# A change to a kernel

A Trainium2 kernel in raw Bass. Each change is traced through the code before it is run; then its result is given, and at the end why.

## The inputs

From the reference program:

~~~python
D_MODEL = 1024
BATCH = 1
SEQ = 256
DEPTH = 2
DEC_BATCH = 8
DEC_SEQ = 8
PAST_LEN = 2048
PAGE_SIZE = 128
PLE_DIM = 256
W_POOL = 512
POOL_WINDOWS = (2, 4, 8, 16)
N_POOL_GROUPS = 4
POOL_GROUP = W_POOL // N_POOL_GROUPS
POOL_BUF = max(POOL_WINDOWS) - 1
W_SCONV = 512
SCONV_K = 3
W_CCONV = 512
CCONV_K = 31
D_FF = 2816
N_BRANCH = 3
IN_COLS = W_POOL + 3 * W_SCONV + 2 * W_CCONV + N_BRANCH * D_MODEL
EPS = 1e-6
kernel_name = "hybrid_pool_shortconv_conformer_decoder_step"
~~~

The reference program's inputs, by name, type and shape:

~~~text
x_prompt: float32 [1, 256, 1024]
x_sample: float32 [8, 8, 1024]
p_prompt: float32 [2, 1, 256, 256]
p_sample: float32 [2, 8, 8, 256]
state_pool: float32 [2, 8, 15, 512]
state_sconv: float32 [2, 8, 2, 512]
state_cconv: float32 [2, 8, 30, 512]
g_f1_pre: float32 [2, 1024]
w_f1_gate: float32 [2, 1024, 2816]
w_f1_up: float32 [2, 1024, 2816]
w_f1_down: float32 [2, 2816, 1024]
g_f1_post: float32 [2, 1024]
g_mix_pre: float32 [2, 1024]
w_in: float32 [2, 1024, 6144]
pool_w: float32 [2, 4, 128, 128]
pool_scale: float32 [2, 512]
w_pool_out: float32 [2, 512, 1024]
sc_conv: float32 [2, 3, 512]
w_sc_out: float32 [2, 512, 1024]
cf_conv: float32 [2, 31, 512]
cf_conv_b: float32 [2, 512]
cf_ln_g: float32 [2, 512]
cf_ln_b: float32 [2, 512]
w_cf_out: float32 [2, 512, 1024]
w_o: float32 [2, 1024, 1024]
g_mix_post: float32 [2, 1024]
g_f2_pre: float32 [2, 1024]
w_f2_gate: float32 [2, 1024, 2816]
w_f2_up: float32 [2, 1024, 2816]
w_f2_down: float32 [2, 2816, 1024]
g_f2_post: float32 [2, 1024]
g_ple_pre: float32 [2, 1024]
w_ple_gate: float32 [2, 1024, 1024]
w_ple_proj: float32 [2, 256, 1024]
g_ple_post: float32 [2, 1024]
g_final: float32 [1024]
~~~

## The kernel

This version passes the check below. Parts that the changes do not touch are left out, as marked.

~~~python
from contextlib import ExitStack
import concourse.bass as bass
from concourse import mybir
F32 = mybir.dt.float32
F32R = mybir.dt.float32r
ALU = mybir.AluOpType
ACT = mybir.ActivationFunctionType
P = 128
DEPTH = 2
D = 1024
DFF = 2816
W = 512
PLE = 256
SEQ, NSEQ, SLEN = 256, 8, 8
T = SEQ + NSEQ * SLEN
TPAD = 384
DT, FT, WT, PT = D // P, DFF // P, W // P, PLE // P
EPS = 1e-6
CK, SK, WMAX = 31, 3, 16
CH, SH, AH = CK - 1, SK - 1, WMAX - 1
def padded(h):
    return h + SEQ + NSEQ * (h + SLEN)
PHASES = [("f1_up", FT // 2, DT), ("f1_dn", DT // 2, FT // 2),
          ("glu", 2, DT), ("short", 2, DT), ("pool", 1, DT), ("bgate", 1, DT),
          ("gate0", 2, DT), ("out0", 1, 2 * WT), ("gate1", 2, DT), ("out1", 1, 2 * WT),
          ("gate2", 2, DT), ("out2", 1, 2 * WT), ("wo", 2, DT),
          ("f2_up", FT // 2, DT), ("f2_dn", DT // 2, FT // 2),
          ("pg", 2, DT)]
PAIRS = {n: p for n, p, _ in PHASES}
HALF = {n: t * P for n, _, t in PHASES}
PAIR0 = {n: sum(p for _, p, _ in PHASES[:i]) for i, (n, _, _) in enumerate(PHASES)}
NPAIR = sum(PAIRS.values())
NHALF = 4 * NPAIR
HMAX = max(HALF.values())
_MOVED = [("f1_up", 4 * PAIRS["f1_up"]), ("glu", 8), ("short", 8), ("pool", 4), ("bgate", 4),
          ("gate0", 8), ("out0", 8), ("gate1", 6), ("poolw", 4), ("gate1b", 2), ("out1", 8),
          ("gate2", 8), ("out2", 8), ("f2_up", 4 * PAIRS["f2_up"]), ("pg", 8)]
MOVED0 = {n: sum(k for _, k in _MOVED[:i]) for i, (n, _) in enumerate(_MOVED)}
NMOVED = sum(k for _, k in _MOVED)
_SQ = [("post1", DT), ("pre1", DT), ("ln", WT), ("post2", DT), ("pre2", DT),
       ("post3", DT), ("pre3", DT), ("post4", DT), ("pre4", DT)]
SQ0 = {n: sum(k for _, k in _SQ[:i]) for i, (n, _) in enumerate(_SQ)}
NSQ = sum(k for _, k in _SQ)
STAT = {n: i for i, (n, _) in enumerate(_SQ)}
NSTAT = len(_SQ)
X0 = {"b1": 0, "m": DT, "b2": 2 * DT, "b3": 3 * DT, "b4": 4 * DT}
NX = 5 * DT
XH0 = {"b1": 0, "m": DT - 1, "b2": 2 * DT - 1, "b3": 3 * DT - 2, "b4": 4 * DT - 3}
NXH = 5 * DT - 4
SIG0 = {"f1": 0, "glu": FT, "gate0": FT + WT, "gate1": FT + WT + DT, "gate2": FT + WT + 2 * DT,
        "f2": FT + WT + 3 * DT, "pg": 2 * FT + WT + 3 * DT}
NSIG = 2 * FT + WT + 4 * DT
TAPS = [(k, t) for k in range(CK) for t in (0, 1)]
TAPS[12:12] = [(0, 3)]
TAPS += [(k, 2) for k in range(CK)]
TAP_AT = {u: i for i, u in enumerate(TAPS)}
NTAP = 2 * len(TAPS)
RING3 = 4
_COLS = [("g_f1_post", DT), ("g_mix_pre", DT), ("g_mix_post", DT), ("g_f2_pre", DT), ("g_f2_post", DT),
         ("g_ple_pre", DT), ("g_ple_post", DT), ("g_next", DT), ("pool_scale", WT), ("cf_conv_b", WT),
         ("cf_ln_g", WT), ("cf_ln_b", WT), ("sc_conv", SK * WT), ("cf_conv", CK * WT)]
COL = {n: sum(k for _, k in _COLS[:i]) for i, (n, _) in enumerate(_COLS)}
NCOL = sum(k for _, k in _COLS)
FIRST_G = DEPTH * NCOL
COUNTS = FIRST_G + DT
NPAR = COUNTS + WT * AH
HISTORY = [WT * NSEQ * k for k in (CH, SH, AH)]
STATES = [WT * (NSEQ + 1) * k for k in (CH, SH, AH)]
def trunk(nc, x, par, side, early, w_proj, streams, y, states):
    with ExitStack() as ctx:
        def sb(name, cols, dt=F32, where=ctx):
            return where.enter_context(nc.sbuf_tensor(name, [P, *cols], dt))
        def sem(name):
            return ctx.enter_context(nc.semaphore(name))
# ... lines 75 to 116 left out
        ps = ctx.enter_context(nc.psum_tensor("ps", [P, 8, 512], F32))
        STATB = 7
        bc = ps[:, STATB, 64:64 + T]
        FIRST_BANKS = (4, 5, 6, 3)
        PROJ = DT * PT * P
# ... lines 122 to 124 left out
        PROJ_BANKS = (4, 5, 6, 3, 2, 0, 1, 3)
        PROJ_DVE = 3
        POOLW_OUT = (ps[:, 5, 0:T], ps[:, 6, 0:T], bc, ps[:, 0, 0:T])
        LONG_SUM = (ps[:, 4, 0:T], ps[:, 5, 0:T], ps[:, 4, 0:T])
        SHORT_SUM = ps[:, 6, 0:T]
# ... lines 130 to 141 left out
        squared = sem("squared")
        f_out = sem("f_out")
        summed = sem("summed")
        stat_full = sem("stat_full")
# ... lines 146 to 196 left out
        def v_half(L, ph, pair, j):
            return L * NHALF + 4 * (PAIR0[ph] + pair) + j + 1
        def v_moved(L, ph, n):
            return L * NMOVED + MOVED0[ph] + n + 5
        def v_sq(L, name, m):
            return L * NSQ + (m + 1 if name is None else DT + SQ0[name] + m + 1)
        def v_f(L, n, m):
            return (L * 3 + n) * DT + m + 3
        def v_stat(L, name):
            return L * NSTAT + (1 if name is None else STAT[name] + 2)
        def v_x(L, b, m):
            return DT + L * NX + X0[b] + m + 1
        def v_xhi(L, b, m):
            return DT + L * NXH + XH0[b] + m + (1 if b == "m" else 0)
        def x_over_proj(L, m):
            return L * DT + min(DT, 2 * (((m + 1) * T - 1) // (2 * PT * P) + 1))
        def v_sig(L, name, m):
            return L * NSIG + SIG0[name] + m + 1
        def prompt(t):
            return t[:, 0:SEQ]
        def sample(t):
            return t[:, SEQ:T].rearrange("p (s t) -> p s t", t=SLEN)
        def pad_prompt(t, hist_rows, at):
            return t[:, at:at + SEQ]
        def pad_sample(t, hist_rows, at, n=SLEN):
            return t[:, hist_rows + SEQ:].rearrange("p (s w) -> p s w", w=hist_rows + SLEN)[:, :, at:at + n]
        def part(i, buf, hist_rows, tile, at):
            row = buf[:, tile, :]
            return pad_sample(row, hist_rows, at) if i else pad_prompt(row, hist_rows, at)
        def tok(i, row):
            return sample(row) if i else prompt(row)
        STEP = [ga[:, 0, :], ga[:, 1, :], gb[:, 0, :], gb[:, 1, :]]
        CHASE_SQ = [bg[:, i, :] for i in range(WT)] + [cc[:, i, :] for i in range(WT)]
        END_SQ = [ssq[:, :]] + CHASE_SQ[1:]
        ENDB = 2
        TAILED = ("post1", "post2", "post4")
        @block.sync
        def _(sp):
            def load_x(c):
                k = slice(c * (DT // 2), (c + 1) * (DT // 2))
                sp.dma_start(h[:, k, :], x.rearrange("p (k t) -> p k t", t=T)[:, k, :]).then_inc(x_in[c], 16)
            def load_first(halves, signal):
                n = HALF["f1_up"]
                src = streams["f1_up"][halves[0] // 2, :, :].rearrange("p (h n) -> p h n", h=2)
                at = halves[0] % 2
                sp.dma_start(raw[:, halves[0]:halves[-1] + 1, 0:n], src[:, at:at + len(halves), :]).then_inc(signal, 16)
            def load_pair(L, ph, pair):
                src = streams[ph]
                for s in range(2):
                    sp.wait_ge(w_lo, L * NHALF + 4 * (PAIR0[ph] + pair) + 2 * s + 2)
                    row = (L * PAIRS[ph] + pair) * 2 + s
                    sp.dma_start(raw[:, 2 * s:2 * s + 2, 0:HALF[ph]],
                                 src[bass.ds(row, 1), :, :].rearrange("a p (h n) -> (a p) h n", h=2)
                                 ).then_inc(raw_in[s], 16)
# ... lines 251 to 260 left out
                sp.sem_inc(tick, 1)
                sp.wait_ge(pw_split, L * 2 + 2)
                sp.dma_start(hist[:, 0:PT * T + WT * P], early[bass.ds(L, 1), :, :].rearrange("a p n -> (a p) n")).then_inc(early_in, 16)
                for ph, n, _ in PHASES:
                    if ph == "f1_dn":
                        sp.wait_ge(pw_split, L * 2 + 4)
                        sp.dma_start(hist[:, 0:sum(HISTORY)],
                                     side[bass.ds(L, 1), :, :].rearrange("a p n -> (a p) n")).then_inc(side_in, 16)
                    if ph == "f2_dn":
                        sp.wait_ge(moved, v_moved(L, "out2", DT - 1))
                        sp.dma_start(proj_raw, w_proj[bass.ds(L, 1), :, :].rearrange("a p n -> (a p) n")).then_inc(proj_in, 16)
                    if n > 2:
                        with sp.Fori(1 if ph == "f1_up" else 0, n) as i:
                            load_pair(L, ph, i)
                    else:
                        for i in range(n):
                            load_pair(L, ph, i)
                if L + 1 < DEPTH:
                    load_pair(L + 1, "f1_up", 0)
            for c in (0, 2):
                sp.wait_ge(y_ready, 2 * c + 2)
                sp.dma_start(y[:, 2 * c * T:(2 * c + 2) * T],
                             f[:, 2 * c:2 * c + 2, :].rearrange("p k t -> p (k t)")).then_inc(stored, 16)
            sp.wait_ge(stored, 16 * (DEPTH + 1 + 4))
        @block.tensor
        def _(pe):
            WARM_SIG, WARM_ROOT, WARM_X = 6, 3, 9
            def products(out, w, n, rhs_hi, rhs_lo, start, stop):
                whi, wlo = w_hi_sb[:, w, n:n + P], w_lo_sb[:, w, n:n + P]
                pe.matmul(out, whi, rhs_hi, start=start, stop=False, skip_group_check=True)
                pe.matmul(out, whi, rhs_lo, start=False, stop=False, skip_group_check=True)
                return pe.matmul(out, wlo, rhs_hi, start=False, stop=stop, skip_group_check=True)
            def wait_half(L, ph, pair, j):
                pe.wait_ge(w_lo, v_half(L, ph, pair, j) + 4)
            def pair_of_x(L, ph, pair, moved0, between={}, stat=None, banks_free=False, xl=None, inside={}):
                for j in range(4):
                    wait_half(L, ph, pair, j)
                    if j < 3 and banks_free:
                        pass
                    else:
                        pe.wait_ge(moved, moved0 + j - 4)
                    for k in range(DT):
                        if xl is not None and j == 0:
                            pe.wait_ge(x_ready, xl + k + 1)
                        if (j, k) in inside:
                            inside[j, k](L, stat)
                        mm = products(ps[:, j, 0:T], j, k * P, x_hi[:, k, :], x_lo[:, k, :], k == 0, k == DT - 1)
                    mm.then_inc(halves_done, 1)
                    if j in between:
                        between[j](L, stat)
            def first_pair(L, ph, xl, new_hi):
                def wait_hi(k):
                    n, at, b = new_hi
                    if k == 0:
                        pe.wait_ge(x0_hi, at * 4 + n + 1)
                    else:
                        pe.wait_ge(xhi_ready, v_xhi(at, b, k))
                def with_hi(j, k):
                    w = slice(k * P, (k + 1) * P)
                    out = ps[:, FIRST_BANKS[j], 0:T]
                    pe.matmul(out, w_hi_sb[:, j, w], x_hi[:, k, :], start=k == 0, stop=False, skip_group_check=True)
                    pe.matmul(out, w_lo_sb[:, j, w], x_hi[:, k, :], start=False, stop=False, skip_group_check=True)
                def with_lo(j, k):
                    return pe.matmul(ps[:, FIRST_BANKS[j], 0:T], w_hi_sb[:, j, k * P:(k + 1) * P], x_lo[:, k, :],
                                     start=False, stop=k == DT - 1, skip_group_check=True)
                for j in range(3):
                    wait_half(L, ph, 0, j)
                for k in range(DT):
                    wait_hi(k)
                    for j in range(3):
                        with_hi(j, k)
                    pe.wait_ge(x_ready, xl + k + 1)
                    for j in range(3):
                        mm = with_lo(j, k)
                        if k == DT - 1:
                            mm.then_inc(halves_done, 1)
                wait_half(L, ph, 0, 3)
                if ph == "pg":
                    pe.wait_ge(proj_act, (L + 1) * (DT - PROJ_DVE))
                for k in range(DT):
                    mm = products(ps[:, FIRST_BANKS[3], 0:T], 3, k * P, x_hi[:, k, :], x_lo[:, k, :], k == 0, k == DT - 1)
                mm.then_inc(halves_done, 1)
            def keep_warm(n, cols=T):
                for _ in range(n):
                    pe.matmul(ps[:, FIRST_BANKS[2], 0:cols], pw_hi[:, 0:P], p_hi[:, 0:cols], start=True, stop=True)
            def sums(L, name):
                n = WT if name == "ln" else DT
                tailed = name in TAILED
                pe.wait_ge(summed, v_sq(L, name, n - 1))
                for t in range(3):
                    mm = pe.matmul(ps[:, STATB, t:t + 1], ssq[:, t * P:(t + 1) * P], ones[:, 0:1], start=t == 0,
                                   stop=not tailed, skip_group_check=True)
                if tailed:
                    if name == "post4":
                        keep_warm(WARM_ROOT)
                    pe.wait_ge(squared, v_sq(L, name, n - 1))
                    for t in range(3):
                        n = min(P, T - t * P)
                        mm = pe.matmul(ps[0:n, STATB, t:t + 1], sq[:, 1, t * P:t * P + n], ones[:, 0:1], start=False,
                                       stop=True, skip_group_check=True)
                mm.then_inc(stat_full, 1)
            def spread(L, name):
                pe.wait_ge(rinv_ready, v_stat(L, name))
                for t in range(3):
                    n = min(P, T - t * P)
                    mm = pe.matmul(ps[:, STATB, 64 + t * P:64 + t * P + n], rinv[:, t:t + 1].broadcast_to([P, P]),
                                   ident[:, 0:n], start=True, stop=True)
                mm.then_inc(bc_full, 1)
            def down(L, ph, banks_left, which, n):
                with pe.Fori(0, PAIRS[ph]) as i:
                    pe.wait_ge(moved, banks_left)
                    for j in range(4):
                        g, c = j % 2, j // 2
                        wait_half(L, ph, i, j)
                        if c == 0:
                            pe.wait_ge(f_out, v_f(L, n, 2 * i + g - 2))
                        pe.wait_ge(mid_ready, L * 2 * FT + which * FT + 2 + (c + 1) * (FT // 2))
                        for k in range(FT // 2):
                            m = c * (FT // 2) + k
                            mm = products(ps[:, g, 0:T], j, k * P, mid_hi[:, m, :], mid_lo[:, m, :], m == 0, m == FT - 1)
                        mm.then_inc(halves_done, 1)
            def narrow(L, ph, kt, rhs_hi, rhs_lo):
                for j in range(4):
                    wait_half(L, ph, 0, j)
                    for c in range(2):
                        q = 2 * j + c
                        pe.wait_ge(moved, v_moved(L, ph, q) - 4)
                        for k in range(kt):
                            mm = products(ps[:, q % 4, 0:T], j, k * 2 * P + c * P, rhs_hi[:, k, :], rhs_lo[:, k, :],
                                          k == 0, k == kt - 1)
                    mm.then_inc(halves_done, 1)
            def very_first_pair():
                for j in range(4):
                    wait_half(0, "f1_up", 0, j)
                    for k in range(DT):
                        if j == 0:
                            pe.wait_ge(x_ready, k + 1)
                        if j == 3 and k == DT // 2:
                            sums(0, None)
                        mm = products(ps[:, FIRST_BANKS[j], 0:T], j, k * P, x_hi[:, k, :], x_lo[:, k, :], k == 0, k == DT - 1)
                    mm.then_inc(halves_done, 1)
            def last_sums():
                for m in range(DT):
                    if m:
                        keep_warm(1)
                    pe.wait_ge(squared, v_sq(DEPTH, None, m))
                    for t in range(3):
                        n = min(P, (T if m else TPAD) - t * P)
                        mm = pe.matmul(ps[0:n, ENDB, t:t + 1], END_SQ[m][:, t * P:t * P + n], ones[:, 0:1],
                                       start=m == 0 and t == 0, stop=m == DT - 1, skip_group_check=True)
                mm.then_inc(stat_full, 1)
            pe.wait_ge(const_ready, 6)
            for L in range(DEPTH):
# ... lines 414 to 425 left out
                keep_warm(WARM_X, T // 2)
                first_pair(L, "glu", v_x(L, "b1", -1), (0, L, "b1"))
                pair_of_x(L, "glu", 1, v_moved(L, "glu", 4), stat="pre1", banks_free=True, inside={(0, 5): sums, (1, 2): spread})
                for ph in ("short", "pool", "bgate", "gate0"):
                    for i in range(PAIRS[ph]):
# ... lines 431 to 434 left out
                def pool_products(L, _):
                    pe.wait_ge(pw_split, L * 2 + 4)
                    for g in range(WT):
                        pe.wait_ge(pm_ready, L * WT + g + 1)
                        if g == 3:
                            pe.wait_ge(moved, v_moved(L, "gate1", 4))
                        out = POOLW_OUT[g]
                        whi, wlo = pw_hi[:, g * P:(g + 1) * P], pw_lo[:, g * P:(g + 1) * P]
                        pe.matmul(out, whi, y1_hi[:, g, :], start=True, stop=False)
                        pe.matmul(out, whi, y1_lo[:, g, :], start=False, stop=False)
                        pe.matmul(out, wlo, y1_hi[:, g, :], start=False, stop=True).then_inc(poolw_done, 1)
# ... lines 446 to 456 left out
                for j in range(4):
                    wait_half(L, "wo", 1, j)
                    pe.wait_ge(f_out, v_f(L, 1, j))
                    for k in range(DT):
                        mm = products(ps[:, j, 0:T], j, k * P, x_hi[:, k, :], x_lo[:, k, :], k == 0, k == DT - 1)
# ... lines 462 to 464 left out
                spread(L, "post2")
                keep_warm(WARM_X, T // 2)
                first_pair(L, "f2_up", v_x(L, "b2", -1), (1, L, "b2"))
                pair_of_x(L, "f2_up", 1, v_moved(L, "f2_up", 4), stat="pre2", banks_free=True, inside={(0, 5): sums, (1, 2): spread})
                with pe.Fori(2, PAIRS["f2_up"]) as i:
                    pair_of_x(L, "f2_up", i, v_moved(L, "f2_up", 4 * i))
                down(L, "f2_dn", v_moved(L, "f2_up", 4 * PAIRS["f2_up"] - 3), 1, 2)
                def project(q):
                    if q == 5:
                        pe.wait_ge(f_out, v_f(L, 2, DT - 1))
                    if q == DT - 1:
                        pe.wait_ge(proj_act, L * (DT - PROJ_DVE) + 1)
                    for k in range(PT):
                        c = (2 * PT * (q // 2) + 2 * k + q % 2) * P
                        ph, pl = p_hi[:, k * T:(k + 1) * T], p_lo[:, k * T:(k + 1) * T]
                        out = ps[:, PROJ_BANKS[q], 0:T]
                        pe.matmul(out, proj_hi[:, c:c + P], ph, start=k == 0, stop=False)
                        pe.matmul(out, proj_hi[:, c:c + P], pl, start=False, stop=False)
                        mm = pe.matmul(out, proj_lo[:, c:c + P], ph, start=False, stop=k == PT - 1)
                    mm.then_inc(proj_done, 1)
                pe.wait_ge(proj_split, L + 1)
                for q in (0, 1):
                    project(q)
                sums(L, "post3")
                project(2)
                spread(L, "post3")
                for q in range(3, DT):
                    project(q)
                pe.wait_ge(proj_dve, L * PROJ_DVE + PROJ_DVE)
                first_pair(L, "pg", v_x(L, "b3", -1), (2, L, "b3"))
                pair_of_x(L, "pg", 1, v_moved(L, "pg", 4), stat="pre3", banks_free=True, inside={(0, 1): sums, (0, 5): spread})
                keep_warm(WARM_SIG)
                sums(L, "post4")
                keep_warm(WARM_ROOT)
                spread(L, "post4")
                keep_warm(WARM_X, T // 2)
            last_sums()
            spread(DEPTH, None)
        @block.scalar
        def _(act):
            def split(L, ph, pair, j):
                if j % 2 == 0:
                    act.wait_ge(raw_in[j // 2], (L * NPAIR + PAIR0[ph] + pair + 1) * 16)
                act.wait_ge(halves_done, v_half(L, ph, pair, j))
                n = HALF[ph]
                act.activation(w_hi_sb[:, j, 0:n], raw[:, j, 0:n], ACT.Copy).then_inc(w_hi, 1)
            def square(src, L, name, m, par):
                act.wait_ge(summed, v_sq(L, name, m - 2))
                act.activation(sq[:, par, :], src, ACT.Square).then_inc(squared, 1)
            def finish_root(L, name):
                act.wait_ge(stat_full, v_stat(L, name))
                twice = 4.0 if name in ("post1", "post3") else 1.0
                width = W if name == "ln" else D
                e = eps[:, 1:2] if twice == 4.0 else eps[:, 0:1]
                act.activation(root[:, :], ps[:, ENDB if L == DEPTH else STATB, 0:3], ACT.Sqrt, bias=e, scale=twice / width).then_inc(root_ready, 1)
            def keep_rb(L, name):
                act.wait_ge(bc_full, v_stat(L, name))
                act.activation(rb[:, :], bc, ACT.Copy).then_inc(rb_ready, 1)
            def output(src, L, name, m, par, gain):
                square(src, L, name, m, par)
                act.activation(f[:, bass.ds(m, 1), :] if not isinstance(m, int) else f[:, m, :], src, ACT.Copy,
                               scale=cur[:, bass.ds(COL[gain] + m, 1)] if not isinstance(m, int)
                               else cur[:, COL[gain] + m:COL[gain] + m + 1]).then_inc(f_out, 1)
            def last_output(src, L, name, m, par, gain, nxt):
                square(src, L, name, m, par)
                act.activation(f[:, m, :], src, ACT.Copy, scale=cur[:, COL[gain] + m:COL[gain] + m + 1]).then_inc(f_out, 1)
                finish_root(L, name)
                split(*nxt, 3)
            def keep_product(L, q):
                act.wait_ge(proj_done, L * DT + q + 1)
                act.activation(gate[:, q, :], ps[:, PROJ_BANKS[q], 0:T], ACT.Copy).then_inc(proj_act, 1)
            def chase(L, n, pre, gain):
                if n == 2:
                    keep_product(L, 3)
                    keep_product(L, 4)
                for m in range(1, DT + 1):
                    if m < DT:
                        act.wait_ge(h_ready, L * 4 * DT + n * DT + m + 1)
                        if n == 2:
                            act.wait_ge(proj_done, x_over_proj(L, m))
                        act.activation(x_hi[:, m, :], h[:, m, :], ACT.Copy,
                                       scale=cur[:, COL[gain] + m:COL[gain] + m + 1]).then_inc(xhi_ready, 1)
                    else:
                        act.wait_ge(h_ready, L * 4 * DT + n * DT + m)
                    act.activation(CHASE_SQ[m - 1], h[:, m - 1, :], ACT.Square).then_inc(squared, 1)
                    if n == 2 and m + 4 < DT:
                        keep_product(L, m + 4)
            def keep_norm(L, pre, ph):
                for j in range(3):
                    split(L, ph, 1, j)
                finish_root(L, pre)
                act.preload_act_table(ACT.Sigmoid)
                keep_rb(L, pre)
                split(L, ph, 1, 3)
            def sigmoid(out, src, L, ph, n):
                act.wait_ge(moved, v_moved(L, ph, n))
                act.activation(out, src, ACT.Sigmoid).then_inc(sig, 1)
            def up_step(L, ph, nxt, pair, prev_pair, split_from=0):
                for j in range(4):
                    if j >= split_from:
                        split(L, nxt, pair, j)
                    if j % 2 == 1:
                        sigmoid(sg[:, j // 2, :], ga[:, j // 2, :], L, ph, 4 * prev_pair + j - 1)
            def down_step(L, ph, nxt, pair, prev_pair, name, gain, last=False):
                for j in range(4):
                    if j >= 2:
                        act.wait_ge(halves_done, v_half(L, ph, prev_pair, j) + 4)
                        if j == 3 and last:
                            last_output(ps[:, 1, 0:T], L, name, DT - 1, 1, gain, (L, nxt, pair))
                            break
                        output(ps[:, j % 2, 0:T], L, name, 2 * prev_pair + j % 2, j % 2, gain)
                    split(L, nxt, pair, j)
            def ffn(L, up, dn, after, name, gain):
                up_step(L, up, up, 1, 0, split_from=4)
                if up == "f1_up":
                    act.wait_ge(early_in, L * 16 + 16)
                    act.activation(p_hi[:, :], p_raw, ACT.Copy).then_inc(pw_hi_ready, 1)
                    act.activation(pw_hi[:, :], pw_raw, ACT.Copy).then_inc(pw_hi_ready, 1)
                with act.Fori(2, PAIRS[up]) as i:
                    up_step(L, up, up, i, i - 1)
                up_step(L, up, dn, 0, PAIRS[up] - 1)
                if up == "f2_up":
                    act.wait_ge(proj_in, L * 16 + 16)
                    act.wait_ge(halves_done, v_half(L, up, PAIRS[up] - 1, 3) + 4)
                    act.activation(proj_hi, proj_raw, ACT.Copy).then_inc(proj_hi_ready, 1)
                act.preload_act_table(ACT.Sqrt)
                with act.Fori(1, PAIRS[dn]) as i:
                    down_step(L, dn, dn, i, i - 1, name, gain)
                down_step(L, dn, after, 0, PAIRS[dn] - 1, name, gain, last=True)
            tap_of_3 = iter(range(1, CK))
            def product3(L):
                k = next(tap_of_3, None)
                if k is None:
                    return
                if k == 1:
                    act.wait_ge(hist_in, L * 6 + 2)
# ... lines 601 to 607 left out
            def gates(L, ph, group, name, m0, nxt, pair):
                for j in range(4):
                    split(L, nxt, pair, j)
                    sigmoid(gate[:, m0 + j, :], ga[:, j % 2, :], L, group, j)
                    product3(L)
# ... lines 613 to 634 left out
            for L in range(DEPTH):
# ... lines 636 to 638 left out
                act.wait_ge(par_ready, L + 1)
                ffn(L, "f1_up", "f1_dn", "glu", "post1", "g_f1_post")
                chase(L, 0, "pre1", "g_mix_pre")
                keep_norm(L, "pre1", "glu")
                for pair in range(2):
                    nxt = [("glu", 1), ("short", 0)][pair]
                    for j in range(4):
                        if pair:
                            split(L, nxt[0], nxt[1], j)
                        if j % 2 == 1:
                            act.wait_ge(moved, v_moved(L, "glu", 4 * pair + j))
                            act.activation(sg[:, j // 2, :], gb[:, j // 2, :], ACT.Sigmoid).then_inc(sig, 1)
                for nxt in (("short", 1), ("pool", 0), ("bgate", 0), ("gate0", 0)):
# ... lines 652 to 676 left out
                for j in range(4):
# ... lines 678 to 683 left out
                    if j == 2:
                        act.preload_act_table(ACT.Sqrt)
                        finish_root(L, "ln")
                        act.preload_act_table(ACT.Sigmoid)
                for t in range(WT):
# ... lines 689 to 706 left out
                split(L, "wo", 0, 3)
                for pair, nxt in ((0, ("wo", 1)), (1, ("f2_up", 0))):
                    for j in range(4):
                        act.wait_ge(halves_done, v_half(L, "wo", pair, j) + 4)
                        if pair == 1 and j == 3:
                            last_output(ps[:, 3, 0:T], L, "post2", DT - 1, 1, "g_mix_post", (L, "f2_up", 0))
                            break
                        output(ps[:, j, 0:T], L, "post2", 4 * pair + j, j % 2, "g_mix_post")
                        split(L, *nxt, j)
                chase(L, 1, "pre2", "g_f2_pre")
                keep_norm(L, "pre2", "f2_up")
                act.wait_ge(staged, L * 6 + 6)
                act.dma_start(states[bass.ds(L, 1), :, :].rearrange("a p n -> (a p) n"), hist[:, :]).then_inc(stored, 16)
                ffn(L, "f2_up", "f2_dn", "pg", "post3", "g_f2_post")
                chase(L, 2, "pre3", "g_ple_pre")
                keep_norm(L, "pre3", "pg")
# ... lines 723 to 730 left out
                act.preload_act_table(ACT.Sqrt)
                finish_root(L, "post4")
                if nxt_layer:
                    split(*nxt_layer, 3)
                if nxt_layer:
                    chase(L, 3, "pre4", "g_next")
            for m in range(DT):
                act.wait_ge(h_ready, DEPTH * 4 * DT - DT + m + 1)
                act.activation(END_SQ[m][:, 0:T], h[:, m, :], ACT.Square).then_inc(squared, 1)
            finish_root(DEPTH, None)
            for c in (1, 3):
                act.wait_ge(y_ready, 2 * c + 2)
                act.dma_start(y[:, 2 * c * T:(2 * c + 2) * T],
                              f[:, 2 * c:2 * c + 2, :].rearrange("p k t -> p (k t)")).then_inc(stored, 16)
            act.wait_ge(stored, 16 * (DEPTH + 1 + 4))
        @block.vector
        def _(dve):
            def split(L, ph, pair, j):
                dve.wait_ge(w_hi, v_half(L, ph, pair, j))
                n = HALF[ph]
                dve.tensor_tensor(w_lo_sb[:, j, 0:n], raw[:, j, 0:n], w_hi_sb[:, j, 0:n].bitcast(F32),
                                  ALU.subtract).then_inc(w_lo, 1)
            def add_square(L, name, m, par, src=None):
                dve.wait_ge(squared, v_sq(L, name, m))
                first = isinstance(m, int) and m == 0
                src = sq[:, par, :] if src is None else src
                ends = name in TAILED and isinstance(m, int) and m == DT - 2
                if first:
                    dve.tensor_copy(ssq[:, 0:T], src).then_inc(summed, 1)
                else:
                    dve.wait_ge(summed, v_sq(L, name, m - 1))
                    dve.tensor_tensor(ssq[:, 0:T], ssq[:, 0:T], src, ALU.add).then_inc(summed, 2 if ends else 1)
            def invert(L, name):
                dve.wait_ge(root_ready, v_stat(L, name))
                dve.reciprocal(rinv[:, :], root[:, :]).then_inc(rinv_ready, 1)
            def keep_product(L, q):
                dve.wait_ge(proj_done, L * DT + q + 1)
                dve.tensor_copy(gate[:, q, :], ps[:, PROJ_BANKS[q], 0:T]).then_inc(proj_dve, 1)
            def ple_h(i):
                c = COL["g_ple_post"] + i
                dve.scalar_tensor_tensor(h[:, i, :], STEP[i % len(STEP)], cur[:, c:c + 1], h[:, i, :], ALU.mult, ALU.add).then_inc(h_ready, 1)
            def boundary(L, n, b, post, pre, gain, nxt):
                g = COL[gain]
                before = L * 4 * DT + n * DT
                def step(i):
                    if i >= len(STEP):
                        dve.wait_ge(h_ready, before + i - len(STEP) + 1)
                    if i == DT - 1 and n < 3:
                        dve.wait_ge(f_out, v_f(L, n, i))
                    dve.tensor_tensor(STEP[i % len(STEP)], (f if n < 3 else gate)[:, i, :], bc, ALU.mult).then_inc(step_t, 1)
                def new_h(i):
                    dve.wait_ge(step_t, before + i + 1)
                    if n < 3:
                        dve.tensor_tensor(h[:, i, :], h[:, i, :], STEP[i % len(STEP)], ALU.add).then_inc(h_ready, 1)
                    else:
                        ple_h(i)
                def x_low(m):
                    if m == 0:
                        dve.wait_ge(x0_hi, L * 4 + n + 1)
                    else:
                        dve.wait_ge(xhi_ready, v_xhi(L, b, m))
                    dve.scalar_tensor_tensor(x_lo[:, m, :], h[:, m, :], cur[:, g + m:g + m + 1],
                                             x_hi[:, m, :].bitcast(F32), ALU.mult, ALU.subtract).then_inc(x_ready, 1)
                if n == 2:
                    keep_product(L, 0)
                    keep_product(L, 1)
                if n == 3:
                    split(*nxt, 1)
                invert(L, post)
                if n == 2:
                    keep_product(L, 2)
                if n == 3:
                    split(*nxt, 2)
                dve.wait_ge(bc_full, v_stat(L, post))
                if n < 3:
                    dve.wait_ge(f_out, v_f(L, n, DT - 2))
                step(0)
                new_h(0)
                dve.wait_ge(h_ready, before + 1)
                if n == 2:
                    dve.wait_ge(proj_done, x_over_proj(L, 0))
                dve.tensor_scalar(x_hi[:, 0, :], h[:, 0, :], cur[:, g:g + 1], None, ALU.mult).then_inc(x0_hi, 1)
                step(1)
                x_low(0)
                new_h(1)
                for i in range(2, DT):
                    step(i)
                    new_h(i)
                    x_low(i - 1)
                x_low(DT - 1)
                split(*nxt, 3)
                for m in range(DT):
                    if m == DT // 2:
                        split(nxt[0], nxt[1], 1, 0)
                    add_square(L, pre, m, None, CHASE_SQ[m])
            def keep_norm(L, n, pre, ph):
                split(L, ph, 1, 1)
                invert(L, pre)
                split(L, ph, 1, 2)
                dve.wait_ge(rb_ready, L * 4 + n + 1)
            def move(out, bank):
                dve.tensor_tensor(out, ps[:, bank, 0:T], rb[:, :], ALU.mult).then_inc(moved, 1)
            def up_step(L, ph, which, nxt, pair, prev_pair, banks, split_from=0):
                for j in range(4):
                    g = j // 2
                    dve.wait_ge(halves_done, v_half(L, ph, prev_pair, j) + 4)
                    if j % 2 == 0:
                        dve.wait_ge(mid_ready, L * 2 * FT + which * FT + 2 * prev_pair + g + 1)
                    move((ga, gb)[j % 2][:, g, :], banks[j])
                    if j >= split_from:
                        split(L, nxt, pair, j)
            def down_step(L, nxt, pair, prev_pair, name, last=False):
                for j in range(4):
                    if j == 2 or j == 3 and not (last and name in TAILED):
                        add_square(L, name, 2 * prev_pair + j % 2, j % 2)
                    if j < 3 or not last:
                        split(L, nxt, pair, j)
            def ffn(L, up, dn, after, which, name):
                up_step(L, up, which, up, 1, 0, FIRST_BANKS, split_from=3)
                if up == "f1_up":
                    dve.wait_ge(pw_hi_ready, L * 2 + 2)
                    dve.tensor_tensor(p_lo[:, :], p_raw, p_hi[:, :].bitcast(F32), ALU.subtract).then_inc(pw_split, 1)
                    dve.tensor_tensor(pw_lo[:, :], pw_raw, pw_hi[:, :].bitcast(F32), ALU.subtract).then_inc(pw_split, 1)
                with dve.Fori(2, PAIRS[up]) as i:
                    up_step(L, up, which, up, i, i - 1, range(4))
                up_step(L, up, which, dn, 0, PAIRS[up] - 1, range(4))
                if up == "f2_up":
                    dve.wait_ge(proj_hi_ready, L + 1)
                    dve.tensor_tensor(proj_lo, proj_raw, proj_hi.bitcast(F32), ALU.subtract).then_inc(proj_split, 1)
                down_step(L, dn, 1, 0, name)
                with dve.Fori(2, PAIRS[dn]) as i:
                    down_step(L, dn, i, i - 1, name)
                down_step(L, after, 0, PAIRS[dn] - 1, name, last=True)
            def gate_step(L, ph, group, pair, nxt, sname, m0, banks=range(4), taps=(), short=False):
                for j in range(4):
                    dve.wait_ge(halves_done, v_half(L, ph, pair, j) + 4)
                    dve.wait_ge(sig, v_sig(L, sname, m0 + j - 2))
                    move(ga[:, j % 2, :], banks[j])
                    split(L, *nxt, j)
                    if short:
                        short_gate(L, j)
                    if j < len(taps):
                        long_taps(L, taps[j])
            todo = iter(TAPS)
            def long_taps(L, n):
                for _ in range(n):
                    k, t = next(todo)
                    c = COL["cf_conv"] + k * WT + t
                    if k == 0:
                        dve.wait_ge(glu_ready, L * WT + t + 1)
                    row = cc[:, t, :]
                    for i in range(2):
                        src = part(i, cbuf, CH, t, k)
                        before = tok(i, row if t == 3 else LONG_SUM[t])
                        dst = tok(i, row) if k == CK - 1 else before
                        if k == 0:
# ... lines 887 to 908 left out
            def short_gate(L, t):
                dve.wait_ge(c3, L * NC3 + 2 * SK * (t + 1))
                dve.wait_ge(moved, v_moved(L, "bgate", t))
                dve.tensor_tensor(f[:, t, :], f[:, t, :], bg[:, t, :], ALU.mult).then_inc(c3, 1)
# ... lines 913 to 929 left out
            for L in range(DEPTH):
# ... lines 931 to 937 left out
                keep_norm(L, 0, None, "f1_up")
                ffn(L, "f1_up", "f1_dn", "glu", 0, "post1")
                boundary(L, 0, "b1", "post1", "pre1", "g_mix_pre", (L, "glu", 0))
                keep_norm(L, 1, "pre1", "glu")
                for n, (ph, pair, nxt) in enumerate([("glu", 0, ("glu", 1)), ("glu", 1, ("short", 0)),
                                                     ("short", 0, ("short", 1)), ("short", 1, ("pool", 0))]):
                    for j in range(4):
# ... lines 945 to 1004 left out
                def x_of_sum(m):
                    dve.wait_ge(xhi_ready, v_xhi(L, "m", m))
                    dve.tensor_tensor(x_lo[:, m, :], f[:, m, :], x_hi[:, m, :].bitcast(F32), ALU.subtract).then_inc(x_ready, 1)
# ... lines 1008 to 1040 left out
                add_branch(2, ("wo", 0), True)
                for pair, nxt in ((0, ("wo", 1)), (1, ("f2_up", 0))):
                    for j in range(4):
                        if pair == 0 or j < 3:
                            add_square(L, "post2", 4 * pair + j, j % 2)
                            split(L, *nxt, j)
                boundary(L, 1, "b2", "post2", "pre2", "g_f2_pre", (L, "f2_up", 0))
                keep_norm(L, 2, "pre2", "f2_up")
                ffn(L, "f2_up", "f2_dn", "pg", 1, "post3")
                boundary(L, 2, "b3", "post3", "pre3", "g_ple_pre", (L, "pg", 0))
                keep_norm(L, 3, "pre3", "pg")
                def embed(m):
                    dve.wait_ge(sig, v_sig(L, "pg", m))
                    dve.tensor_tensor(gate[:, m, :], gate[:, m, :], sg[:, m % RING3, :], ALU.mult).then_inc(ple_out, 1)
# ... lines 1055 to 1093 left out
        def _(pool):
            def wait_alone(s, value):
                pool.wait_ge(s, value)
                pool.sem_inc(tick, 1)
# ... lines 1098 to 1111 left out
            NPS = sum(g + 1 + 3 + 1 + 1 for g in range(WT))
            steps = [sum(k + 1 + 5 for k in range(g)) for g in range(WT)]
            tap_of_3 = iter(range(1, CK))
            def add3(L, n=1):
                for _ in range(n):
                    k = next(tap_of_3)
                    pool.wait_ge(prod3, L * (CK - 1) + k)
                    if k == 1:
                        pool.wait_ge(tap, L * NTAP + 2 * TAP_AT[0, 3] + 2)
                    else:
                        pool.wait_ge(tap3, L * (CK - 1) + k - 1)
                    pool.tensor_tensor(cc[:, 3, :], cc[:, 3, :], sg[:, k % RING3, :], ALU.add).then_inc(tap3, 1)
            def pooling(L, g):
                n = L * NPS + steps[g]
                w, wide = 2 << g, padded(AH)
                src, s = abuf[:, g, :], 0
                pool.wait_ge(moved, v_moved(L, "pool", g))
                for k in range(g + 1):
                    a, d = 2 * (1 << k) - 1, 1 << k
                    dst = win[:, k % 2, :]
                    pool.tensor_tensor(dst[:, a:wide], src[:, a:wide], src[:, a - d:wide - d], ALU.add).then_inc(pstep, 1)
                    s += 1
                    if k:
# ... lines 1135 to 1140 left out
                wait_alone(pstep, n + s)
                pool.tensor_scalar(src[:, AH:wide], src[:, AH:wide], 1.0 / w, None, ALU.mult).then_inc(pstep, 1)
                s += 1
                pool.wait_ge(pstep, n + s)
# ... lines 1145 to 1158 left out
            pool.memset(gb[:, 1, :], 0.0).then_inc(stored, 16)
            pool.memset(sg[:, 1, :], 0.0).then_inc(f_out, 2)
            pool.memset(sg[:, 0, :], 0.0).then_inc(pw_split, 2)
            pool.wait_ge(const_ready, 4)
# ... lines 1163 to 1166 left out
            for L in range(DEPTH):
# ... lines 1168 to 1180 left out
                for t in range(WT):
                    pool.wait_ge(sig, v_sig(L, "glu", t))
                    for view in (0, 1):
                        dst = pad_sample(cbuf[:, t, :], CH, CH) if view else pad_prompt(cbuf[:, t, :], CH, CH)
# ... lines 1185 to 1219 left out
                def add_branch(b):
                    for m in range(DT):
                        pool.wait_ge(moved, v_moved(L, f"out{b}", m))
                        if b == 2:
                            pool.wait_ge(added, L * 2 * DT + m + 1)
                        pool.tensor_tensor(f[:, m, :], f[:, m, :], gb[:, m % 2, :], ALU.add).then_inc(added, 1)
# ... lines 1226 to 1239 left out
                add_branch(2)
                with pool.Fori(0, PAIRS["f2_up"]) as i:
                    hidden(L, "f2_up", 1, i)
def _tiles(w, rows, cols):
    w = w.reshape(*w.shape[:-2], rows, P, cols, P)
    return w.swapaxes(-3, -2)
def _slots(halves):
    import numpy as np
    d, n, t = halves.shape[:3]
    a = halves.reshape(d, n // 2, 2, t, P, P).transpose(0, 1, 4, 2, 3, 5)
    return np.ascontiguousarray(a.reshape(d * (n // 2), P, 2 * t * P))
def _layout(i):
    import numpy as np
# ... lines 1253 to 1264 left out
    gate = lambda n: z[:, 6 * WT + n * DT:6 * WT + (n + 1) * DT]
    st["glu"], st["short"] = _slots(pairs(blk(4), blk(5))), _slots(pairs(blk(1), blk(3)))
    st["pool"], st["bgate"] = _slots(blk(0)), _slots(blk(2))
    for n, (b, w) in enumerate(((1, "w_sc_out"), (0, "w_pool_out"), (2, "w_cf_out"))):
# ... lines 1269 to 1276 left out
    def cols(a):
        return a.reshape(-1, P).T
    nxt = np.concatenate([i["g_f1_pre"][1:], i["g_final"][None]])
    blocks = []
# ... lines 1281 to 1290 left out
    def feature_major(prompt, sample, k):
        a = np.concatenate([prompt.reshape(SEQ, -1), sample.reshape(NSEQ * SLEN, -1)])
        return a.T.reshape(k, P, T).transpose(1, 0, 2).reshape(P, k * T)
    x = feature_major(i["x_prompt"], i["x_sample"], DT)
    p = np.stack([feature_major(i["p_prompt"][l], i["p_sample"][l], PT) for l in range(DEPTH)])
# ... lines 1296 to 1302 left out
    arrays = dict(x=x, par=par, side=side, early=np.concatenate([p, pw], 2), proj=proj, **{f"w_{k}": v for k, v in st.items()})
    return {f"in_{k}": np.ascontiguousarray(v) for k, v in arrays.items()}
def kernel(**inputs):
    import numpy as np
# ... lines 1307 to 1310 left out
    a = {n: nc.dram_tensor(n, v.shape, F32, kind="ExternalInput").ap() for n, v in arrays.items()}
    y = nc.dram_tensor("out_y", (P, DT * T), F32, kind="ExternalOutput").ap()
    states = nc.dram_tensor("out_states", (DEPTH, P, sum(STATES)), F32, kind="ExternalOutput").ap()
# ... lines 1314 to 1326 left out
    got += [new[n, i] for i in range(2) for n in "asc"]
    return tuple(np.ascontiguousarray(g) for g in got)
~~~

## The check

Each version is built for the chip and then run in the instruction-level simulator with its race detector on. The run must end, and the outputs must be finite and agree with the reference within bounds. A version can fail by a data race, a semaphore race, a deadlock, NaN or inf, wrong values, a read of memory that it has not written, or a refusal by the build. The simulator fills memory that was never written with NaN and refuses most reads of bytes that still belong to an earlier tile.

## Change 1, to the kernel above

~~~diff
--- before.py
+++ after.py
@@ -323,17 +323,22 @@
                 def with_lo(j, k):
                     return pe.matmul(ps[:, FIRST_BANKS[j], 0:T], w_hi_sb[:, j, k * P:(k + 1) * P], x_lo[:, k, :],
                                      start=False, stop=k == DT - 1, skip_group_check=True)
-                for j in range(3):
+                wide = 4 if ph in ("glu", "f2_up") else 3
+                for j in range(wide):
                     wait_half(L, ph, 0, j)
+                if ph == "f2_up":
+                    pe.wait_ge(f_out, v_f(L, 1, DT - 1))
                 for k in range(DT):
                     wait_hi(k)
-                    for j in range(3):
+                    for j in range(wide):
                         with_hi(j, k)
                     pe.wait_ge(x_ready, xl + k + 1)
-                    for j in range(3):
+                    for j in range(wide):
                         mm = with_lo(j, k)
                         if k == DT - 1:
                             mm.then_inc(halves_done, 1)
+                if wide == 4:
+                    return
                 wait_half(L, ph, 0, 3)
                 if ph == "pg":
                     pe.wait_ge(proj_act, (L + 1) * (DT - PROJ_DVE))
@@ -527,9 +532,13 @@
                                else cur[:, COL[gain] + m:COL[gain] + m + 1]).then_inc(f_out, 1)
             def last_output(src, L, name, m, par, gain, nxt):
                 square(src, L, name, m, par)
+                if name in TAILED:
+                    split(*nxt, 3)
+                    finish_root(L, name)
                 act.activation(f[:, m, :], src, ACT.Copy, scale=cur[:, COL[gain] + m:COL[gain] + m + 1]).then_inc(f_out, 1)
-                finish_root(L, name)
-                split(*nxt, 3)
+                if name not in TAILED:
+                    finish_root(L, name)
+                    split(*nxt, 3)
             def keep_product(L, q):
                 act.wait_ge(proj_done, L * DT + q + 1)
                 act.activation(gate[:, q, :], ps[:, PROJ_BANKS[q], 0:T], ACT.Copy).then_inc(proj_act, 1)
@@ -801,6 +810,8 @@
                     keep_product(L, 2)
                 if n == 3:
                     split(*nxt, 2)
+                elif n < 2:
+                    split(*nxt, 3)
                 dve.wait_ge(bc_full, v_stat(L, post))
                 if n < 3:
                     dve.wait_ge(f_out, v_f(L, n, DT - 2))
@@ -818,7 +829,8 @@
                     new_h(i)
                     x_low(i - 1)
                 x_low(DT - 1)
-                split(*nxt, 3)
+                if n >= 2:
+                    split(*nxt, 3)
                 for m in range(DT):
                     if m == DT // 2:
                         split(nxt[0], nxt[1], 1, 0)
~~~

### Trace

1. The diff, in order.
 - `first_pair`: `wide` is 4 for `glu` and `f2_up`. Half 3, bank `FIRST_BANKS[3]` = 3, joins the k loop. All four w_lo waits move to the front, `f2_up` adds a wait on `f_out`, and the function returns before the old tail.
 - `last_output`: for post1 and post2, ACT order becomes square, `split(*nxt, 3)`, `finish_root`, then the copy to `f[:, 7]` with its `f_out`. The post3 order stays.
 - `boundary` on DVE: for n = 0 and 1, `split(*nxt, 3)` moves from after `x_low(DT - 1)` to after `invert`. n = 2 and 3 keep the old place.

2. Semaphore offsets. `v_half(L, ph, pair, j)` is 4·index + j + 1, and a finished half is awaited as `v_half + 4`, so the counters carry an offset of 4. `v_f(L, n, m)` = 8(3L + n) + m + 3, and the Pool memset gives `f_out` 2 first. At L = 0, n = 1, m = 7 the value is 18, which is 2 + 8 + 8 and thus exactly the last wo output. At L = 1 it is 42 = 2 + 24 + 16. The new wait is reachable and exact.

3. Does PE get w_lo for half 3 before it needs it? PE runs the sums, then `spread`, which waits `rinv_ready`, then waits w_lo for half 3. DVE runs `invert`, then `split(*nxt, 3)`, which waits w_hi. ACT's `split` 3 comes before its `finish_root`, so it is already issued when `root_ready` fires. That split waits `halves_done` at `v_half(L, "glu", 0, 3)`, meaning half 3 of the last f1_dn pair. The line `act.wait_ge(halves_done, v_half(L, ph, prev_pair, j) + 4)` has already met that count. Nothing in this chain waits for `first_pair`, so no cycle appears.

4. Would the old DVE place have deadlocked with the 4-wide loop, and does it remain for any wide phase? `boundary` n = 0 feeds glu and n = 1 feeds f2_up; both use the early split. n = 2 feeds pg and n = 3 feeds the next f1_up, where `wide` is 3 and half 3 is awaited after `x_ready` reaches its eighth value. The sets match.

5. Are the weight buffers free and full? ACT `split` 3 reads `raw[:, 3, :]` without its own `raw_in` wait, because only even j waits. Its j = 2 split ran just before, in `down_step` and in the wo loop, and waited `raw_in[1]`, which covers slots 2 and 3. `w_hi_sb[:, 3]` is freed by `halves_done`. DVE's write of `w_lo_sb[:, 3]` waits w_hi, which follows that same wait. Increment order on w_lo is still 0, 1, 2, 3 and then pair 1 half 0, since the last is in the add_square loop. SP reloads on w_lo, so it merely reloads slots 2 and 3 sooner, after both reads.

6. Does the delayed ACT copy block the statistics? `finish_root` for post2 waits `stat_full`. The tailed sums need `squared` for m = 7, and the square is still first in `last_output`. `summed` for m = 6 is raised by 2, which covers the missing last add. The unseen lines before `spread(L, "post2")` include whatever issues those sums; the diff does not touch them. The copy is needed by `step(7)` on DVE and by the new PE wait. ACT reaches it after `finish_root` with no wait on those consumers.

7. Bank 1 in f1_dn: ACT now copies `ps[:, 1, 0:T]` after the root. What stops PE from writing bank 1 too early? In between PE writes bank 7 (sums, spread), bank 6 (`keep_warm`), banks 4, 5, 6, 3 and, at `glu` pair 1, j = 0, bank 0. Its next bank 1 write is `glu` pair 1, j = 1, with `banks_free=True` and no moved wait. `first_pair` has waited `x_ready` at xl + 8 by then. That increment is `x_low(7)`, later on DVE than `step(7)`, which follows `dve.wait_ge(f_out, v_f(L, n, i))`. The copy is therefore complete. The Trainium skill's PSUM page makes two engines on one bank and quadrant a collision, so this ordering mattered.

8. Bank 3 for f2_up: wo pair 1, j = 3 wrote bank 3, and ACT reads it twice, by square and by copy. PE would otherwise start `with_hi(3, 0)` after only `x0_hi`, which does not imply the copy. The added `pe.wait_ge(f_out, v_f(L, 1, DT - 1))` precedes the k loop and is raised by the copy itself; the square completed earlier, since PE read its result after `squared`. The collision is closed.

9. Bank 3 for glu has no added wait. Who last read it? The last f1_up pair's half 3 was moved by DVE, `move(...)` at j = 3, then DVE issued `split` of f1_dn pair 0, half 3. PE waited w_lo for that half in `down`. DVE is a strict FIFO in the skill's PSUM page, and the w_lo increment sits on the later DVE instruction. In addition, at c = 1 the `mid_ready` wait asks for all FT middle tiles; the body of `hidden` is left out, but the w_lo path suffices. f1_dn itself uses only banks 0 and 1. No reader of bank 3 remains.

10. Accumulation for j = 3: at k = 0 `with_hi` starts with `start=True`, the later ones add, and `with_lo` at k = 7 stops. Each half is in its own bank, so a start clears only that bank's bits. The products are the same three terms per k: hi·hi, lo·hi, hi·lo. The sum order differs from `products` slightly, but is that of halves 0 to 2.

11. `halves_done` on the wide path: at k = 7 the four `with_lo` calls increment in order 0 to 3, a total of 4, the same as before. The early return skips the old half 3, so nothing is counted twice. ACT's `keep_norm` splits of pair 1 wait these values, and for `f2_up` DVE's `up_step` moves half 3 from `FIRST_BANKS[3]` = 3 as before. The next write of bank 3 by pair 1, j = 3 waits `moved0 + 3 - 4`, the move of half 3.

12. Other reorderings: `f[:, 7]` is written later. For n = 1 its earlier content fed `x_of_sum`, whose `x_ready` PE awaited before the wo products finished, so the overwrite stays safe. DVE `step(7)` waits for the new value. The ACT `chase` follows the copy in queue order, and `xhi_ready` is not reached from before it. ACT's copy reads bank 3 or 1 while spread writes bank 7, which are different banks.

13. Weighing. No fault survived. The riskiest new access is PE's early write of bank 3 in f2_up while ACT may still copy out of it, closed by the `f_out` wait with the exact value 18 (42 in layer 1). Next comes bank 1 after the delayed f1 copy, closed by `step(7)` through `x_ready`. The forecast is that the version ends and matches the reference.

Verdict before the run: it passes the check (chance of passing: 90 in 100).

### Result

The version passed the check. It also gave the right result on a Trainium2 chip.

## Why change 1 passed

A near version failed with a data race:

~~~text
PsumBankConflict: PSUM bank conflict (core 0): PE WRITE(ps) and the earlier Activation READ(ps) both use PSUM bank 3, partitions 0-31, and nothing orders them: the earlier instruction is Activation instruction #338 and engine PE is only synchronized with Activation instructions through #337.
Prior Instruction I-7679 : ACT Activation out=[dt.float32@f_set+2240:[[2560, 128], [1, 320]]] in=[dt.float32@ps_set+1536:[[4096, 128], [1, 320]], 0, dt.float32@cur_set+23:[[216, 128], [1, 1]], 0] func=ActivationFunctionType.Copy  update:S[f_out]++1
[cut]
~~~

From that version to this one:

~~~diff
--- before.py
+++ after.py
@@ -327,4 +327,6 @@
                 for j in range(wide):
                     wait_half(L, ph, 0, j)
+                if ph == "f2_up":
+                    pe.wait_ge(f_out, v_f(L, 1, DT - 1))
                 for k in range(DT):
                     wait_hi(k)
~~~

The riskiest place is PSUM bank 3 in `f2_up`. Half 3 of `wo` pair 1 leaves its output there. ACT reads it for the square and again for the copy to `f[:, 7, :]`. The change puts that copy behind `finish_root` in `last_output` and lets `first_pair` write bank 3 at k = 0. The waits on `rinv_ready` and `x0_hi` do not cover the copy, because DVE had waited only for `v_f(L, n, DT - 2)`.

The line `pe.wait_ge(f_out, v_f(L, 1, DT - 1))` closes this. Its values are 18 and 42, reached by the copy's own increment.

The near version differs by that wait alone. Its message names the pair: a PE write, and an ACT Copy from `ps_set+1536` (3 · 512, bank 3) to `f_set+2240` (7 · 320) with scale at `cur_set+23` (16 + 7, `g_mix_post`). PE was synchronized only through #337, likely the root just ahead of the copy. In the kernel before the change, the copy stood before `finish_root`, so the root chain covered it.

The deciding rule, from the message and the PSUM page, is that two engines' accesses to one bank and quadrant need an order. For `glu` the delayed copy reads bank 1, whose next write comes after `x_ready` and so after `step(7)`.

The trace in hindsight. The forecast was right. Step 8 decided it: it named the same copy, bank and missing order that the near version's message reports, and step 2 gave the wait's exact values, 18 and 42. Step 7 closes the delayed `f1_dn` copy by printed waits, but PE's calls between `down` and `keep_warm` there (lines 414 to 425) are left out, and step 9 closes bank 3 for `glu` through the `w_lo` increment behind DVE's last move. Step 6 leans on left-out lines for the issue of the post2 sums, and step 11 on left-out lines for the `glu` move of half 3. The pass settles these doubts for the simulator, and the chip run gave the right result.

To carry over. When a PSUM read is moved behind the instruction whose semaphore released the next writer, or a matmul into that bank is moved earlier, check that the writer's waits, direct or through another engine, cover the last read itself, for example by a count that this read or a later compute instruction of its engine raises.
